# A change to a kernel

A Trainium2 kernel in raw Bass. Each change is traced through the code before it is run; then its result is given, and at the end why.

## The inputs

From the reference program:

~~~python
D_MODEL = 1024
BATCH = 1
SEQ = 2048
DEPTH = 1
CHUNK = 64
RET_HEADS = 4
RET_DK = 128
RET_DV = 128
GDN_HEADS = 4
GDN_DK = 128
GDN_DV = 128
CONV_WIDTH = 4
D_FF = 4 * D_MODEL
ROPE_BASE = 10000.0
NORM_EPS = 1e-6
RET_QK_W = RET_HEADS * RET_DK
RET_W = RET_HEADS * RET_DV
GDN_QK_W = GDN_HEADS * GDN_DK
GDN_W = GDN_HEADS * GDN_DV
MIX_W = RET_W + GDN_W
CONV_CH = 2 * GDN_QK_W + GDN_W
D_IN = 2 * RET_QK_W + 2 * RET_W + 2 * GDN_QK_W + 2 * GDN_W + 2 * GDN_HEADS
N_MOD = 6
kernel_name = "hybrid_retention_gdn_adaln_block"
_drawn_inputs = setup_inputs
def setup_inputs(seed: int = 0) -> dict:
    key = jax.random.key(seed)
    ks = jax.random.split(key, 20)
    f32 = jnp.float32
    nrm = lambda k, shape, s: jax.random.normal(k, shape, f32) * s
    dt = jnp.exp(jax.random.uniform(ks[7], (DEPTH, GDN_HEADS), f32, np.log(1e-3), np.log(1e-1)))
    return {
        "x": nrm(ks[0], (BATCH, SEQ, D_MODEL), 1.0),
        "c": nrm(ks[1], (BATCH, D_MODEL), 1.0),
        "ada_w": nrm(ks[2], (DEPTH, D_MODEL, N_MOD * D_MODEL), 0.5 * D_MODEL ** -0.5),
        "ada_b": nrm(ks[3], (DEPTH, N_MOD * D_MODEL), 0.02),
        "norm_mix_w": 1.0 + nrm(ks[4], (DEPTH, D_MODEL), 0.02),
        "w_in": nrm(ks[5], (DEPTH, D_MODEL, D_IN), D_MODEL ** -0.5),
        "conv_w": nrm(ks[6], (DEPTH, CONV_WIDTH, CONV_CH), CONV_WIDTH ** -0.5),
        "a_log": jnp.log(jax.random.uniform(ks[8], (DEPTH, GDN_HEADS), f32, 1.0, 16.0)),
        "dt_bias": dt + jnp.log(-jnp.expm1(-dt)),
        "ret_norm_w": 1.0 + nrm(ks[9], (DEPTH, RET_W), 0.02),
        "gdn_norm_w": 1.0 + nrm(ks[10], (DEPTH, GDN_DV), 0.02),
        "w_out": nrm(ks[11], (DEPTH, MIX_W, D_MODEL), MIX_W ** -0.5),
        "norm_mlp_w": 1.0 + nrm(ks[12], (DEPTH, D_MODEL), 0.02),
        "w_ff1": nrm(ks[13], (DEPTH, D_MODEL, D_FF), D_MODEL ** -0.5),
        "w_ff2": nrm(ks[14], (DEPTH, D_FF, D_MODEL), D_FF ** -0.5),
        "norm_final_w": 1.0 + nrm(ks[15], (D_MODEL,), 0.02),
    }
def setup_inputs(seed=0):
    import zlib
    import numpy as np
    out = dict(_drawn_inputs(seed))
    spreads = {}
    factors = {'norm_mix_w': 8.0,
     'a_log': 2.884,
     'ret_norm_w': 28.47,
     'gdn_norm_w': 27.304,
     'norm_mlp_w': 21.592,
     'norm_final_w': 7.884}
    for name, (base, spread) in spreads.items():
        noise = np.random.default_rng([zlib.crc32(name.encode()), seed]).standard_normal(out[name].shape)
        drawn = base * np.exp(spread * noise) if base else spread * noise
        out[name] = __import__('jax').numpy.asarray(drawn.astype(out[name].dtype))
    for name, factor in factors.items():
        out[name] = (out[name] * factor).astype(out[name].dtype)
    return out
~~~

## The kernel

This version passes the check below. Parts that the changes do not touch are left out, as marked.

~~~python
from contextlib import ExitStack
import numpy as np
import concourse.bass as bass
from concourse import mybir
ACT = mybir.ActivationFunctionType
ALU = mybir.AluOpType
AX = mybir.AxisListType
F32 = mybir.dt.float32
F32R = mybir.dt.float32r
P = 128
D = 1024
SEQ = 2048
NT = 512
NB = SEQ // NT
KT = D // P
HEADS = 4
SUB = NT // P
# ... lines 18 to 22 left out
HIST = TAPS - 1
UNIT = 8
GK, GQ, GV, RK, RQ, RV, RG, GZ = range(UNIT)
# ... lines 26 to 42 stand in the diff
unit_start conv_steps tanh_k tanh_q tanh_v tanh_rg tanh_gz y_k y_q y_v y_rg y_gz
swap_k swap_q rot_cos_k rot_sin_k rot_cos_q rot_sin_q rot_k rot_q
gstrict d_out gc_out d_exp gc_exp d_mask beta_d
# ... lines 46 to 53 left out
def build(nc, xT, w_all, w_gate, ada_w, c_col, ada_b, norms, par, masks, cos, sin, gate_par, out):
    ctx = ExitStack()
    with ctx:
        def sb(name, shape, dt=F32):
            return ctx.enter_context(nc.sbuf_tensor(name, shape, dt))
        S = {n: ctx.enter_context(nc.semaphore(n)) for n in SEMAPHORES}
        hT = sb("hT", [P, 2, KT, NT], F32R)
        mT = sb("mT", [P, 2, KT, NT], F32R)
        w2 = sb("w2", [P, 2, HALVES, 4 * P], F32R)
        raw = sb("raw", [P, NRAW, KT * P])
        x1 = sb("x1", [P, KT, NT])
# ... lines 65 to 67 left out
        mixing = sb("mixing", [P, 16, NT])
# ... lines 69 to 71 left out
        pg = sb("pg", [P, 3, HIST + NT])
        pr = sb("pr", [P, 5, NT])
        gts = sb("gts", [P, 2, NT])
# ... lines 75 to 80 stand in the diff
        para = sb("para", [P, HEADS, PAR])
        cur = sb("cur", [P, PAR])
        gb = sb("gb", [P, HEADS, 2 * SUB])
# ... lines 84 to 91 left out
        wg = sb("wg", [P, KT, 8])
        wgs = sb("wgs", [P, 2, KT, 8], F32R)
        ident, ones, upper, strict = (consts[:, i, :] for i in range(4))
        mod = ab[:, 0:48]
        A1, B1, GA, A2, B2, GM, WF = (ab[:, 48 + i * KT:48 + (i + 1) * KT] for i in range(7))
        ccol = ab[:, 104:112]
        adab = ab[:, 112:160]
        nrm = small[:, 0:24]
# ... lines 100 to 111 left out
        scol = small[:, 208:216]
        stmp = small[:, 216:224]
        acc = ctx.enter_context(nc.psum_tensor("acc", [P, 2, 512], F32))
        pm = ctx.enter_context(nc.psum_tensor("pm", [P, 6, 512], F32))
        bA, bB, bC, bD_, bE, bF = (pm[:, i, :] for i in range(6))
# ... lines 117 to 119 left out
        def by_sub(ap):
            return ap.rearrange("p (t c) -> p t c", t=SUB)
        def over_tokens(col4):
            return col4.unsqueeze(2).to_broadcast([P, SUB, P])
# ... lines 124 to 129 stand in the diff
            return UNIT + HEADS * UNIT * b + UNIT * u
        OUT0 = HEADS * UNIT
        FF0 = OUT0 + KT
        def norm_no(b, which):
# ... lines 134 to 149 stand in the diff
            e.dma_start(ab[:, 112:160], ada_b).then_inc(S["mod_par_in"], 16)
            e.dma_start(nrm, norms).then_inc(S["mod_par_in"], 16)
# ... lines 152 to 173 stand in the diff
                        load(quarter_of(b, 0) + q, i, q * 4 + i)
            for i in range(2):
                load(quarter_of(NB, 0), i, i)
        @block.tensor
        def _(e):
            def step(q, i, half, k, x, bank, first, last):
                local = 2 * i + half
                if k == 0:
                    e.wait_ge(S["w_lo"], 8 * q + local + 1)
                slot = local % HALVES
                whi = w2[:, 0, slot, k * P:(k + 1) * P]
                wlo = w2[:, 1, slot, k * P:(k + 1) * P]
                e.matmul(bank, whi, x[:, 0, :], start=first, stop=False)
# ... lines 187 to 195 stand in the diff
                e.wait_ge(S["diag_ready"], n + 1)
                e.matmul(bA, ones, dg, start=True, stop=True).then_inc(S["row_ready"], 1)
            def gate_columns(m, hn):
                e.wait_ge(S["h_lo"], KT * (hn + 1))
                for t in range(SUB):
                    o = bB[:, 32 + 8 * t:40 + 8 * t]
                    for k in range(KT):
                        hi, lo = hT[:, 0, k, t * P:(t + 1) * P], hT[:, 1, k, t * P:(t + 1) * P]
                        e.matmul(o, hi, wgs[:, 0, k, :], start=k == 0, stop=False)
                        e.matmul(o, hi, wgs[:, 1, k, :], start=False, stop=False)
                        mm = e.matmul(o, lo, wgs[:, 0, k, :], start=False, stop=k == KT - 1)
                mm.then_inc(S["gate_out"], 1)
            def four(bank, lhs, rhs):
                for t in range(SUB):
                    m = e.matmul(sub(bank, t), sub(lhs, t), sub(rhs, t), start=True, stop=True)
                return m
            def turn(bank, x):
# ... lines 213 to 225 stand in the diff
                        e.wait_ge(S["gstrict"], n + 1)
                        for t in range(SUB):
                            m = e.matmul(sub(bA, t), sub(gs, t), upper, start=True, stop=True)
# ... lines 229 to 304 left out
                    if s in range(47, 63, 4):
                        t = (s - 47) // 4
                        e.wait_ge(S["r_ready"], SUB * n + t + 1)
                        e.matmul(sub(bE, t), sub(U, t), rv_[:, 0, :], start=True, stop=True).then_inc(S["tr_out"], 1)
                    if s in range(49, 65, 4):
                        t = (s - 49) // 4
                        e.wait_ge(S["vnew_ready"], SUB * n + t + 1)
                        if t == 0:
                            e.wait_ge(S["kd_ready"], n + 1)
# ... lines 314 to 329 stand in the diff
            for s in range(UNIT * KT):
                i, k = s // KT, s % KT
# ... lines 332 to 346 stand in the diff
                for j in range(KT):
                    if j >= 2:
                        e.wait_ge(S["out_evac"], KT * b + j - 1)
# ... lines 350 to 355 stand in the diff
                        if i >= 2 or after == "ff1":
                            e.wait_ge(S["ff1_evac"], NG * FFG * b + FFG * g + i - 1)
                        elif after == "ff2":
                            e.wait_ge(S["ff2_evac"], 2 * NG * FFG * b + 2 * FFG * (g - 1) - 1 + i)
                        else:
                            e.wait_ge(S["out_evac"], KT * (b + 1))
                        for k in range(KT):
                            if after == "out" and i == 0:
                                e.wait_ge(S["h_lo"], KT * (2 + 2 * b) + k + 1)
                            step(q, i, k // 4, k % 4, mT[:, :, k, :], acc[:, i % 2, :], k == 0, k == KT - 1)
                def ff2(q, g, par, after):
                    e.wait_ge(S["hid_lo"], NG * FFG * b + FFG * (g + 1))
                    for o in range(2 * FFG):
                        if o >= 2 or after == "ff2":
                            e.wait_ge(S["ff2_evac"], 2 * NG * FFG * b + 2 * FFG * g + o - 1)
                        else:
                            e.wait_ge(S["ff1_evac"], NG * FFG * b + FFG * (g + 2) - 1 + o)
                        for k in range(FFG):
                            step(q, o // 2, o % 2, k, hid[:, par, :, k, :], acc[:, o % 2, :], k == 0, k == FFG - 1)
                ffq = quarter_of(b, FF0)
# ... lines 376 to 378 left out
                with e.Fori(0, ff_pairs) as r:
                    ff1(ffq + 3 + 4 * r, 2 * r + 2, 0, "ff2")
                    ff2(ffq + 4 + 4 * r, 2 * r + 1, 1, "ff1")
# ... lines 382 to 405 stand in the diff
                    e.wait_ge(S["xn_ready"], KT * hn + j + 1)
                    if j >= 2:
                        e.wait_ge(S["h_lo"], KT * hn + j - 1)
                    e.activation(io[:, 2 + j % 2, :], io[:, j % 2, :], ACT.Identity, scale=A[:, j:j + 1],
                                 bias=B[:, j:j + 1]).then_inc(S["hf_ready"], 1)
                    e.wait_ge(S["hf_ready"], KT * hn + j + 1)
                    e.activation(dst[:, 0, j, :], io[:, 2 + j % 2, :], ACT.Copy).then_inc(S["h_hi"], 1)
            def gate_exps(m):
                e.wait_ge(S["gate_steps"], GSTEPS * m + 3)
                e.activation(gu, gu, ACT.Exp, scale=-1.0).then_inc(S["gate_exp"], 1)
                e.activation(gbt, gbt, ACT.Exp, scale=-1.0).then_inc(S["gate_exp"], 1)
            def evac(n, q, i):
                e.wait_ge(S["w_used"], 8 * q + 2 * i + 2)
                if n is not None:
# ... lines 420 to 425 left out
                        e.wait_ge(S["rt_out"], n + 1)
                    else:
# ... lines 428 to 434 stand in the diff
                        hi(q, s // 4 + 3)
                    if s % 8 == 0 and s:
                        evac(n, q, s // 8 - 1)
# ... lines 438 to 443 stand in the diff
                        e.wait_ge(S["conv_steps"], 12 * n + 4)
                        e.activation(th, yk, ACT.Tanh, scale=0.5).then_inc(S["tanh_k"], 1)
                    if s == 4:
                        e.wait_ge(S["d_out"], n + 1)
                        e.activation(Dm, bA, ACT.Exp).then_inc(S["d_exp"], 1)
# ... lines 449 to 487 left out
                    if s in range(47, 63, 4):
# ... lines 489 to 492 left out
                        e.activation(rv_[:, 1, :], sub(bE, t), ACT.Copy,
                                     scale=cgb[:, SUB + t:SUB + t + 1]).then_inc(S["vnew_ready"], 1)
                evac(n, q, UNIT - 1)
                e.wait_ge(S["go_steps"], 6 * n + 2)
                e.activation(sqk, og, ACT.Square).then_inc(S["gsq"], 1)
            e.wait_ge(S["mod_par_in"], 64)
            e.activation(scol, ccol, ACT.Exp, scale=-1.0).then_inc(S["silu_c"], 1)
            e.activation(negA, gpar[:, 0:4], ACT.Exp).then_inc(S["silu_c"], 1)
            e.wait_ge(S["const_in"], 32)
            e.activation(wgs[:, 0, :, :], wg[:, :, :], ACT.Copy).then_inc(S["wg_split"], 1)
# ... lines 503 to 536 stand in the diff
                        f = NG * FFG * b + FFG * g + i
                        hi(q, 2 * i + 3)
                        hi(q, 2 * i + 4)
                        e.wait_ge(S["w_used"], 8 * q + 2 * i + 2)
                        if i >= 2:
                            e.wait_ge(S["ff1_evac"], f - 1)
                        e.activation(io[:, i % 2, :], acc[:, i % 2, :], ACT.Relu).then_inc(S["ff1_relu"], 1)
                        if i == 0:
                            e.wait_ge(S["w_used"], 8 * q)
                        e.wait_ge(S["ff1_evac"], f + 1)
                        e.activation(hid[:, par, 0, i, :], io[:, 2 + i % 2, :], ACT.Copy).then_inc(S["hid_hi"], 1)
                def ff2(q):
                    for i in range(FFG):
                        hi(q, 2 * i + 3)
                        hi(q, 2 * i + 4)
                ffq = quarter_of(b, FF0)
                ff1(ffq, 0, 0)
                ff1(ffq + 1, 1, 1)
                ff2(ffq + 2)
                with e.Fori(0, ff_pairs) as r:
                    ff1(ffq + 3 + 4 * r, 2 * r + 2, 0)
# ... lines 558 to 566 stand in the diff
            for q in OSEM:
                e.wait_ge(q, 32 * NB)
        @block.vector
        def _(e):
            one = 1.0
            def row_of(n):
                e.wait_ge(S["colsum_ready"], n + 1)
                e.tensor_scalar(ms, bB[:, 0:2 * SUB:2], 1.0 / D, EPS, ALU.mult, ALU.add).then_inc(S["ms_ready"], 1)
# ... lines 575 to 594 stand in the diff
                    ins.then_inc(S["gate_steps"], 1)
                    done[0] += 1
# ... lines 597 to 632 left out
            def unit_start(b, u, n):
                e.wait_ge(S["gates_done"], b + 1)
                e.wait_ge(S["proj_evac"], proj_of(b, u))
                e.wait_ge(S["state_kept"], 2 * n)
                e.wait_ge(S["mix_g"], 3 * n)
                e.tensor_scalar(cur[:, :], para[:, u, :], one, None, ALU.mult).then_inc(S["unit_start"], 1)
                e.tensor_scalar(cgb[:, :], gb[:, u, :], one, None, ALU.mult).then_inc(S["unit_start"], 1)
                e.tensor_scalar(Sr[:, :], states[:, 0, u, :], one, None, ALU.mult).then_inc(S["unit_start"], 1)
                e.tensor_scalar(Sg[:, :], states[:, 1, u, :], one, None, ALU.mult).then_inc(S["unit_start"], 1)
                h3 = hist[:, u, :].rearrange("p (a c) -> p a c", a=3)
                e.tensor_scalar(pg[:, :, 0:HIST], h3, one, None, ALU.mult).then_inc(S["unit_start"], 1)
                e.wait_ge(S["unit_start"], 6 * n + 5)
                e.tensor_scalar(h3, pg[:, :, NT:NT + HIST], one, None, ALU.mult).then_inc(S["unit_start"], 1)
                e.wait_ge(S["unit_start"], 6 * n + 6)
# ... lines 647 to 655 left out
            def rotate(n, i, swap, sin_, cos_, done):
# ... lines 657 to 660 left out
                e.tensor_tensor(rot[:, i, :], rot[:, i, :], swp, ALU.add).then_inc(done, 1)
            def mixed(n, sem, bank, w, gate, y, dst):
                e.scalar_tensor_tensor(out=y, in0=bank, scalar=w, in1=gate, op0=ALU.mult, op1=ALU.mult).then_inc(sem, 1)
                e.wait_ge(sem, 3 * n + 1)
# ... lines 665 to 672 stand in the diff
                        conv(n, GK, yk)
                    if s == 2:
# ... lines 675 to 793 left out
            e.memset(mhalf, -0.5).then_inc(S["host_consts"], 1)
            e.memset(states[:, :, :, :], 0.0).then_inc(S["host_consts"], 1)
            e.memset(hist[:, :, :], 0.0).then_inc(S["host_consts"], 1)
            e.wait_ge(S["silu_c"], 2)
            e.wait_ge(S["mod_par_in"], 64)
            e.tensor_scalar(negA, negA, -1.0, None, ALU.mult).then_inc(S["silu_v"], 1)
            e.tensor_scalar(scol, scol, one, None, ALU.add).then_inc(S["silu_v"], 1)
            e.wait_ge(S["silu_v"], 2)
            e.reciprocal(scol, scol).then_inc(S["silu_v"], 1)
# ... lines 803 to 853 stand in the diff
                        e.wait_ge(S["ff1_relu"], f + 1)
# ... lines 855 to 867 stand in the diff
                ff2(ffq + 2, 0)
                with e.Fori(0, ff_pairs) as r:
                    ff1(2 * r + 2)
# ... lines 871 to 878 stand in the diff
                    if j >= 4:
                        e.wait_ge(OSEM[j % 4], 16 * (2 * b + 1))
                    e.scalar_tensor_tensor(out=io[:, j % 4, :], in0=x1[:, j, :], scalar=WF[:, j:j + 1], in1=bA,
                                           op0=ALU.mult, op1=ALU.mult).then_inc(S["o_ready"], 1)
        @block.gpsimd
        def _(e):
# ... lines 885 to 891 stand in the diff
                e.tensor_tensor(rstd, ms, mhalf[:, 0:4], ALU.pow).then_inc(S["rstd_ready"], 1)
            def low_parts(hn, dst):
                for j in range(KT):
                    e.wait_ge(S["h_hi"], KT * hn + j + 1)
                    e.tensor_tensor(dst[:, 1, j, :], io[:, 2 + j % 2, :], dst[:, 0, j, :].bitcast(F32),
                                    ALU.subtract).then_inc(S["h_lo"], 1)
            def unit(b, n, q):
                e.wait_ge(S["w_used"], 8 * quarter_of(b, 0))
                for s in range(UNIT * KT):
                    if s % 4 == 0:
                        lo(q, s // 4 + 3)
                    if s == 0:
                        e.wait_ge(S["unit_start"], 6 * n + 6)
                        e.tensor_tensor(by_sub(gs), over_subs(strict), over_tokens(cgb[:, 0:SUB]), ALU.mult).then_inc(S["gstrict"], 1)
                        e.wait_ge(S["cs_in"], 32 + 32 * b)
                        e.tensor_tensor(rot[:, 0, :], pr[:, 0, :], cs[:, 0, :], ALU.mult).then_inc(S["rot_cos_k"], 1)
                    if s == 2:
                        e.tensor_tensor(rot[:, 1, :], pr[:, 1, :], cs[:, 0, :], ALU.mult).then_inc(S["rot_cos_q"], 1)
                    if s == 5:
                        e.wait_ge(S["d_exp"], n + 1)
                        e.tensor_tensor(by_sub(Dm), by_sub(Dm), over_subs(upper), ALU.mult).then_inc(S["d_mask"], 1)
                    if s == 7:
                        e.wait_ge(S["d_mask"], n + 1)
                        e.tensor_tensor(by_sub(bD), by_sub(Dm), over_tokens(cgb[:, SUB:2 * SUB]), ALU.mult).then_inc(S["beta_d"], 1)
                    if s == 12:
                        e.wait_ge(S["ss_steps"], 3 * n + 3)
                        e.tensor_tensor(nkq, ss, mhalf, ALU.pow).then_inc(S["nk_ready"], 1)
                    if s == 17:
                        e.wait_ge(S["lt_ready"], n + 1)
                        e.tensor_tensor(by_sub(Lm), by_sub(LT), over_subs(lmask[:, 0, :]), ALU.mult).then_inc(S["lvl_mask"], 1)
                    if 18 <= s <= 38 and s % 4 == 2:
                        l = (s - 18) // 4 + 1
                        if l == 1:
                            e.wait_ge(S["u_first"], n + 1)
                        else:
                            e.wait_ge(S["x_out"], (LEVELS - 1) * n + l - 1)
                        e.tensor_tensor(by_sub(Lm), by_sub(LT), over_subs(lmask[:, l, :]), ALU.mult).then_inc(S["lvl_mask"], 1)
                    if s == 33:
                        e.wait_ge(S["ro_steps"], 6 * n + 5)
                        e.tensor_tensor(rrs, rva, mhalf[:, 0:4], ALU.pow).then_inc(S["rpow"], 1)
                    if s == 41:
                        e.wait_ge(S["kt_out"], n + 1)
                        e.wait_ge(S["gc_exp"], n + 1)
# ... lines 935 to 941 stand in the diff
            rms_power(0)
            low_parts(0, hT)
            for i in range(UNIT):
# ... lines 945 to 953 stand in the diff
                    lo(quarter_of(b, OUT0), j + 3)
                rms_power(norm_no(b, 1))
                low_parts(2 + 2 * b, mT)
                def ff1(q, g, par):
                    for i in range(FFG):
                        lo(q, 2 * i + 3)
                        lo(q, 2 * i + 4)
                        e.wait_ge(S["hid_hi"], NG * FFG * b + FFG * g + i + 1)
                        e.tensor_tensor(hid[:, par, 1, i, :], io[:, 2 + i % 2, :], hid[:, par, 0, i, :].bitcast(F32),
                                        ALU.subtract).then_inc(S["hid_lo"], 1)
                def ff2(q):
                    for i in range(2 * FFG):
                        lo(q, i + 3)
                ffq = quarter_of(b, FF0)
# ... lines 968 to 977 left out
def constants():
    r = np.arange(P)
    f = np.float32
    masks = np.zeros((P, 4 + LEVELS, P), f)
# ... lines 982 to 1005 left out
def layout(x, c, ada_w, ada_b, norm_mix_w, w_in, conv_w, a_log, dt_bias, ret_norm_w, gdn_norm_w, w_out,
           norm_mlp_w, w_ff1, w_ff2, norm_final_w):
    masks, cos, sin, par = constants()
# ... lines 1009 to 1012 left out
    w_in, w_out, w1, w2 = w_in[0], w_out[0], w_ff1[0], w_ff2[0]
    first = {RQ: 0, RK: 512, RV: 1024, RG: 1536, GQ: 2048, GK: 2560, GV: 3072, GZ: 3584}
    stream = []
    for u in (1, 2, 3, 0):
        for i in range(UNIT):
            at = first[i] + u * P
# ... lines 1019 to 1021 left out
    def ff1(g):
        for i in range(FFG):
            at = (g * FFG + i) * P
            stream.append(tile(w1[:, at:at + P]))
    def ff2(g):
        rows = w2[g * FFG * P:(g + 1) * FFG * P].reshape(FFG, P, KT, P)
        for i in range(FFG):
            part = rows[:, :, 2 * i:2 * i + 2, :]
            stream.append(part.transpose(1, 2, 0, 3).reshape(P, KT * P))
# ... lines 1031 to 1038 left out
        for slot, which in ((GK, 1), (GQ, 0), (GV, 2)):
# ... lines 1040 to 1071 left out
~~~

## The check

Each version is built for the chip and then run in the instruction-level simulator with its race detector on. The run must end, and the outputs must be finite and agree with the reference within bounds. A version can fail by a data race, a semaphore race, a deadlock, NaN or inf, wrong values, a read of memory that it has not written, or a refusal by the build. The simulator fills memory that was never written with NaN and refuses most reads of bytes that still belong to an earlier tile.

## Change 1, to the kernel above

~~~diff
--- before.py
+++ after.py
@@ -26,17 +26,17 @@
 FFG = 4
 NG = FF // P // FFG
 TILES_PER_BLOCK = HEADS * UNIT + KT + NG * 2 * FFG
-NRAW = 4
+NRAW = 2
 HALVES = 4
 LEVELS = 7
 PAR_MASK = 32
 PAR = PAR_MASK + P
 (C_RETW, C_GDNW, C_QDEC, C_KDEC, C_SDEC) = range(12, 17)
 SEMAPHORES = """
-const_in cs_in par_in mod_par_in host_consts
-raw0 raw1 raw2 raw3 w_hi w_lo w_used
-ada0 ada1 ada2 silu_c ada_sums mod_cols mod_ready
-sq_ready sq_added colsum_ready ms_ready rstd_ready diag_ready row_ready xn_ready
+const_in lmask_in cs_in par_in mod_par_in host_consts
+raw0 raw1 w_hi w_lo w_used
+ada0 ada1 ada2 ada3 silu_c ada_sums mod_cols mod_ready
+sq_ready sq_added colsum_ready ms_ready rstd_ready diag_ready row_ready row_kept xn_ready
 hf_ready h_hi h_lo
 wg_split gate_out gate_steps gate_exp
 proj_evac out_evac ff1_relu ff1_evac hid_hi hid_lo ff2_evac
@@ -75,6 +75,7 @@
         rot = sb("rot", [P, 2, NT])
         rs = sb("rs", [P, 3, NT])
         io = sb("io", [P, 4, NT])
+        row1 = sb("row1", [P, NT])
         cs = sb("cs", [P, 2, NT])
         consts = sb("consts", [P, 4, P])
         lmask = sb("lmask", [P, LEVELS, P])
@@ -124,6 +125,7 @@
         def over_subs(m):
             return m.unsqueeze(1).to_broadcast([P, SUB, P])
         sqrow, dg = th, swp
+        sqrow_last = mixing[:, 0, :]
         def tile_of(b, phase_tile):
             return UNIT + TILES_PER_BLOCK * b + phase_tile
         def proj_of(b, u):
@@ -134,16 +136,19 @@
             return 1 + 3 * b + which
         OUT0 = HEADS * UNIT
         FF0 = OUT0 + KT
-        RAWSEM = (S["raw0"], S["raw1"], S["raw2"], S["raw3"])
-        ADASEM = (S["ada0"], S["ada1"], S["ada2"])
+        RAWSEM = (S["raw0"], S["raw1"])
+        ADASEM = (S["ada0"], S["ada1"], S["ada2"], S["ada3"])
+        ada_at = [k % 4 for k in range(KT)] + [k % 3 for k in range(2 * KT)]
+        ada_turn = [ada_at[:k].count(ada_at[k]) for k in range(3 * KT)]
         OSEM = (S["o_dma0"], S["o_dma1"], S["o_dma2"], S["o_dma3"])
         GSTEPS = 19
         ff_pairs = NG // 2 - 1
         def quarter_of(b, t):
             return (UNIT + t) // 4 + (TILES_PER_BLOCK // 4) * b
         def ada_slot(k):
-            return mixing[:, 4 * (k % 3):4 * (k % 3) + 4, :].rearrange("p a n -> p (a n)")
-        ada_acc = mixing[:, 12:16, :].rearrange("p a n -> p (a n)")
+            at = 4 * ada_at[k]
+            return mixing[:, at:at + 4, :].rearrange("p a n -> p (a n)")
+        ada_acc = [x.rearrange("p a n -> p (a n)") for x in (io[:, :, :], x1[:, 0:4, :], x1[:, 4:8, :])]
         @block.sync
         def _(e):
             e.dma_start(ab[:, 104:112], c_col).then_inc(S["mod_par_in"], 16)
@@ -152,22 +157,28 @@
             e.dma_start(gpar, gate_par).then_inc(S["mod_par_in"], 16)
             e.dma_start(consts[:, :, :], masks[:, 0:4, :]).then_inc(S["const_in"], 16)
             e.dma_start(wg[:, :, :], w_gate).then_inc(S["const_in"], 16)
+            def load(q, i, index, wait=True):
+                if wait:
+                    e.wait_ge(S["w_lo"], 8 * q + 2 * (i - NRAW) + 2)
+                e.dma_start(raw[:, i % NRAW, :], w_all[index]).then_inc(RAWSEM[i % NRAW], 16)
             for k in range(3 * KT):
-                if k >= 3:
-                    e.wait_ge(S["ada_sums"], k - 2)
-                e.dma_start(ada_slot(k), ada_w[k // KT, k % KT]).then_inc(ADASEM[k % 3], 16)
+                if ada_turn[k]:
+                    before = max(j for j in range(k) if ada_at[j] == ada_at[k])
+                    e.wait_ge(S["ada_sums"], before + 1)
+                e.dma_start(ada_slot(k), ada_w[k // KT, k % KT]).then_inc(ADASEM[ada_at[k]], 16)
                 if k == 3:
+                    load(0, 0, (HEADS - 1) * UNIT, wait=False)
+                    load(0, 1, (HEADS - 1) * UNIT + 1, wait=False)
                     e.dma_start(x1[:, :, :], xT[0]).then_inc(S["x1_in"], 16)
-                    e.dma_start(lmask[:, :, :], masks[:, 4:4 + LEVELS, :]).then_inc(S["const_in"], 16)
+                    e.dma_start(lmask[:, :, :], masks[:, 4:4 + LEVELS, :]).then_inc(S["lmask_in"], 16)
                     e.dma_start(para[:, :, :], par).then_inc(S["par_in"], 16)
                     e.dma_start(cs[:, 0, :], cos[0]).then_inc(S["cs_in"], 16)
                     e.dma_start(cs[:, 1, :], sin[0]).then_inc(S["cs_in"], 16)
-            def load(q, i, index, wait=True):
-                if wait:
-                    e.wait_ge(S["w_lo"], 8 * q + 2 * i + 2 - 8)
-                e.dma_start(raw[:, i, :], w_all[index]).then_inc(RAWSEM[i], 16)
-            for i in range(UNIT):
-                load(i // 4, i % 4, (HEADS - 1) * UNIT + i, wait=i >= 4)
+                if k in (10, 13, 16, 19):
+                    i = 2 + (k - 10) // 3
+                    load(i // 4, i % 4, (HEADS - 1) * UNIT + i)
+            for i in range(6, UNIT):
+                load(i // 4, i % 4, (HEADS - 1) * UNIT + i)
             with e.Fori(0, NB) as b:
                 with e.Fori(0, TILES_PER_BLOCK // 4) as q:
                     for i in range(4):
@@ -187,9 +198,8 @@
                 e.matmul(bank, whi, x[:, 1, :], start=False, stop=False)
                 m = e.matmul(bank, wlo, x[:, 0, :], start=False, stop=last)
                 return m.then_inc(S["w_used"], 1) if k == 3 else m
-            def stats(n):
+            def stats(n, sqrow=sqrow):
                 e.wait_ge(S["sq_added"], (KT - 1) * (n + 1))
-                e.wait_ge(S["x1_in"], 16)
                 for t in range(SUB):
                     m = e.matmul(bB[:, 2 * t:2 * t + 2], sub(sqrow, t), ones[:, 0:2], start=True, stop=True)
                 m.then_inc(S["colsum_ready"], 1)
@@ -213,13 +223,15 @@
                 for t in range(SUB):
                     m = e.transpose(sub(bank, t), sub(x, t), ident)
                 return m
-            def unit(b, u, n, q, pt):
+            def unit(b, u, n, q, pt, new_h=False):
                 e.wait_ge(S["proj_evac"], pt)
                 e.wait_ge(S["ff2_evac"], 2 * NG * FFG * b)
                 for s in range(UNIT * KT):
                     i, k = s // KT, s % KT
                     if k == 0 and i >= 2:
                         e.wait_ge(S["proj_evac"], pt + i - 1)
+                    if new_h and i == 0:
+                        e.wait_ge(S["h_lo"], KT * (1 + 2 * b) + k + 1)
                     step(q + i // 4, i % 4, k // 4, k % 4, hT[:, :, k, :], acc[:, i % 2, :],
                              k == 0, k == KT - 1)
                     if s == 3:
@@ -314,16 +326,19 @@
                             e.wait_ge(S["ro_steps"], 6 * n + 6)
                         e.matmul(sub(bD_, t), sub(knat, t), rv_[:, 1, :], start=True, stop=True).then_inc(S["upd_out"], 1)
                         e.matmul(sub(bA, t), sub(attn, t), rv_[:, 1, :], start=True, stop=True).then_inc(S["o2_out"], 1)
+                if new_h:
+                    e.wait_ge(S["r_ready"], SUB * (n + 1))
+                    gate_columns(b + 1, 1 + 2 * b)
                 e.wait_ge(S["go_steps"], 6 * n + 6)
                 turn(bE, og).then_inc(S["go_t"], 1)
             e.wait_ge(S["const_in"], 32)
-            for g in range(3):
+            def mod_columns(g, bank):
                 e.wait_ge(S["ada_sums"], KT * (g + 1))
                 for j in range(16):
-                    m = e.matmul(bA[:, 2 * (16 * g + j):2 * (16 * g + j) + 2], ada_acc[:, j * P:(j + 1) * P],
+                    m = e.matmul(bank[:, 2 * (16 * g + j):2 * (16 * g + j) + 2], ada_acc[g][:, j * P:(j + 1) * P],
                                  ones[:, 0:2], start=True, stop=True)
                 m.then_inc(S["mod_cols"], 1)
-            e.wait_ge(S["mod_ready"], 1)
+            mod_columns(0, bC)
             stats(0)
             e.wait_ge(S["wg_split"], 2)
             gate_columns(0, 0)
@@ -332,15 +347,21 @@
                 if k == 0 and i >= 2:
                     e.wait_ge(S["proj_evac"], i - 1)
                 step(i // 4, i % 4, k // 4, k % 4, hT[:, :, k, :], acc[:, i % 2, :], k == 0, k == KT - 1)
+            mod_columns(1, bC)
+            mod_columns(2, bC)
+            e.wait_ge(S["mod_ready"], 2)
             e.wait_ge(S["par_in"], 16)
-            e.wait_ge(S["const_in"], 48)
+            e.wait_ge(S["const_in"], 32)
+            e.wait_ge(S["lmask_in"], 16)
             with e.Fori(0, NB) as b:
-                with e.Fori(0, HEADS - 1) as u:
+                with e.Fori(0, HEADS - 2) as u:
                     unit(b, u, b * HEADS + u, quarter_of(b, 0) + u * (UNIT // 4), proj_of(b, u))
-                e.wait_ge(S["mix_g"], 3 * (HEADS * b + HEADS - 1))
+                e.wait_ge(S["mix_g"], 3 * (HEADS * b + HEADS - 2))
                 stats(norm_no(b, 0))
-                gate_columns(b + 1, 1 + 2 * b)
-                unit(b, HEADS - 1, b * HEADS + HEADS - 1, quarter_of(b, (HEADS - 1) * UNIT), proj_of(b, HEADS - 1))
+                e.wait_ge(S["row_kept"], b + 1)
+                unit(b, HEADS - 2, b * HEADS + HEADS - 2, quarter_of(b, (HEADS - 2) * UNIT), proj_of(b, HEADS - 2))
+                unit(b, HEADS - 1, b * HEADS + HEADS - 1, quarter_of(b, (HEADS - 1) * UNIT), proj_of(b, HEADS - 1),
+                     new_h=True)
                 e.wait_ge(S["mix_r"], 3 * HEADS * (b + 1))
                 e.wait_ge(S["mix_g"], 3 * HEADS * (b + 1))
                 e.wait_ge(S["proj_evac"], proj_of(b, HEADS))
@@ -350,6 +371,7 @@
                     for k in range(KT):
                         step(quarter_of(b, OUT0) + j // 4, j % 4, k // 4, k % 4, mT[:, :, k, :],
                                  acc[:, j % 2, :], k == 0, k == KT - 1)
+                e.wait_ge(S["gates_done"], b + 2)
                 stats(norm_no(b, 1))
                 def ff1(q, g, par, after):
                     for i in range(FFG):
@@ -382,24 +404,24 @@
                     ff1(ffq + 5 + 4 * r, 2 * r + 3, 1, "ff2")
                     ff2(ffq + 6 + 4 * r, 2 * r + 2, 0, "ff1")
                 ff2(ffq + 2 * NG - 1, NG - 1, 1, "ff2")
-                stats(norm_no(b, 2))
+                stats(norm_no(b, 2), sqrow_last)
         @block.scalar
         def _(e):
             def hi(q, local):
                 tile = local // 2
-                e.wait_ge(RAWSEM[tile % 4], 16 * (q + tile // 4 + 1))
+                e.wait_ge(RAWSEM[tile % NRAW], 16 * (2 * q + tile // NRAW + 1))
                 if not isinstance(q, int) or 8 * q + local >= HALVES:
                     e.wait_ge(S["w_used"], 8 * q + local - HALVES + 1)
-                e.activation(w2[:, 0, local % HALVES, :], raw[:, tile % 4, local % 2 * NT:(local % 2 + 1) * NT],
+                e.activation(w2[:, 0, local % HALVES, :], raw[:, tile % NRAW, local % 2 * NT:(local % 2 + 1) * NT],
                              ACT.Copy).then_inc(S["w_hi"], 1)
-            def squares(n, b):
+            def io_written(b):
                 for q in OSEM:
                     e.wait_ge(q, 32 * b)
-                for j in range(KT):
-                    if j >= 3:
-                        e.wait_ge(S["sq_added"], (KT - 1) * n + j - 2)
-                    dst = sqrow if j == 0 else io[:, j % 2, :]
-                    e.activation(dst, x1[:, j, :], ACT.Square).then_inc(S["sq_ready"], 1)
+            def square(n, j, sqrow=sqrow):
+                if j >= 3:
+                    e.wait_ge(S["sq_added"], (KT - 1) * n + j - 2)
+                dst = sqrow if j == 0 else io[:, j % 2, :]
+                e.activation(dst, x1[:, j, :], ACT.Square).then_inc(S["sq_ready"], 1)
             def modulated(hn, dst, A, B, used, count):
                 e.wait_ge(used, count)
                 for j in range(KT):
@@ -428,7 +450,7 @@
                         e.wait_ge(S["y_rg"] if i == RG else S["y_gz"], n + 1)
                 dst = pg[:, i, HIST:HIST + NT] if i < 3 else pr[:, i - 3, :]
                 e.activation(dst, acc[:, i % 2, :], ACT.Copy).then_inc(S["proj_evac"], 1)
-            def unit(b, n, q, pt):
+            def unit(b, n, q, pt, rows=0):
                 e.wait_ge(S["w_used"], 8 * quarter_of(b, 0))
                 for s in range(UNIT * KT):
                     if s % 4 == 0:
@@ -438,6 +460,8 @@
                     if s == 1:
                         e.wait_ge(S["proj_evac"], pt)
                         e.wait_ge(S["ro_steps"], 6 * n)
+                        if rows:
+                            e.wait_ge(S["row_kept"], b + 1)
                         e.activation(swp[0:64, :], pr[64:128, 0, :], ACT.Copy).then_inc(S["swap_k"], 1)
                         e.activation(swp[64:128, :], pr[0:64, 0, :], ACT.Copy).then_inc(S["swap_k"], 1)
                     if s == 2:
@@ -503,34 +527,43 @@
             for h in range(3):
                 hi(0, h)
             e.wait_ge(S["x1_in"], 16)
-            e.wait_ge(S["mod_ready"], 1)
-            squares(0, 0)
+            e.wait_ge(S["mod_cols"], 1)
+            for j in range(KT):
+                square(0, j)
             modulated(0, hT, A1, B1, S["mod_ready"], 1)
-            gate_exps(0)
             for i in range(UNIT):
                 hi(0, 2 * i + 3)
                 hi(0, 2 * i + 4)
                 evac(None, 0, i)
+                if i == 0:
+                    gate_exps(0)
             with e.Fori(0, NB) as b:
                 e.wait_ge(S["o_ready"], KT * b)
+                e.wait_ge(S["mod_cols"], 3)
                 e.dma_start(x1[:, :, :], xT[(b + 1) % NB]).then_inc(S["x1_in"], 16)
-                with e.Fori(0, HEADS - 1) as u:
+                with e.Fori(0, HEADS - 2) as u:
                     unit(b, b * HEADS + u, quarter_of(b, 0) + u * (UNIT // 4), proj_of(b, u))
                 e.wait_ge(S["x1_in"], 32 + 32 * b)
-                squares(norm_no(b, 0), b)
+                io_written(b)
+                for j in range(KT):
+                    square(norm_no(b, 0), j)
+                unit(b, b * HEADS + HEADS - 2, quarter_of(b, (HEADS - 2) * UNIT), proj_of(b, HEADS - 2), rows=1)
                 modulated(1 + 2 * b, hT, A1, B1, S["w_used"], 8 * quarter_of(b, (HEADS - 1) * UNIT))
                 e.wait_ge(S["xn_ready"], KT * (2 + 2 * b))
                 e.dma_start(x1[:, :, :], xT[b]).then_inc(S["x1_in"], 16)
+                unit(b, b * HEADS + HEADS - 1, quarter_of(b, (HEADS - 1) * UNIT), proj_of(b, HEADS - 1))
                 gate_exps(b + 1)
-                unit(b, b * HEADS + HEADS - 1, quarter_of(b, (HEADS - 1) * UNIT), proj_of(b, HEADS - 1))
                 e.wait_ge(S["rot_q"], HEADS * (b + 1))
                 e.dma_start(cs[:, 0, :], cos[(b + 1) % NB]).then_inc(S["cs_in"], 16)
                 e.dma_start(cs[:, 1, :], sin[(b + 1) % NB]).then_inc(S["cs_in"], 16)
                 for j in range(KT):
                     hi(quarter_of(b, OUT0), 2 * j + 3)
+                    if j:
+                        e.wait_ge(S["out_evac"], KT * b + j)
+                        square(norm_no(b, 1), j - 1)
                     hi(quarter_of(b, OUT0), 2 * j + 4)
                 e.wait_ge(S["out_evac"], KT * (b + 1))
-                squares(norm_no(b, 1), b)
+                square(norm_no(b, 1), KT - 1)
                 modulated(2 + 2 * b, mT, A2, B2, S["w_used"], 8 * quarter_of(b, FF0))
                 def ff1(q, g, par):
                     for i in range(FFG):
@@ -558,9 +591,13 @@
                     ff2(ffq + 4 + 4 * r)
                     ff1(ffq + 5 + 4 * r, 2 * r + 3, 1)
                     ff2(ffq + 6 + 4 * r)
-                ff2(ffq + 2 * NG - 1)
+                for o in range(KT):
+                    hi(ffq + 2 * NG - 1, o + 3)
+                    if o:
+                        e.wait_ge(S["ff2_evac"], 2 * NG * FFG * (b + 1) - KT + o)
+                        square(norm_no(b, 2), o - 1, sqrow_last)
                 e.wait_ge(S["ff2_evac"], 2 * NG * FFG * (b + 1))
-                squares(norm_no(b, 2), b)
+                square(norm_no(b, 2), KT - 1, sqrow_last)
                 for j in range(KT):
                     e.wait_ge(S["o_ready"], KT * b + j + 1)
                     e.dma_start(out[b, :, j, :], io[:, j % 4, :]).then_inc(OSEM[j % 4], 16)
@@ -575,20 +612,17 @@
                 e.wait_ge(S["rstd_ready"], n + 1)
                 e.tensor_tensor(by_sub(dg), over_subs(ident), over_tokens(rstd), ALU.mult).then_inc(S["diag_ready"], 1)
                 e.wait_ge(S["row_ready"], n + 1)
-            def sum_squares(n):
-                for j in range(1, KT):
-                    e.wait_ge(S["sq_ready"], KT * n + j + 1)
-                    if j > 1:
-                        e.wait_ge(S["sq_added"], (KT - 1) * n + j - 1)
-                    e.tensor_tensor(sqrow, sqrow, io[:, j % 2, :], ALU.add).then_inc(S["sq_added"], 1)
-            def normed(n, hn):
-                sum_squares(n)
-                row_of(n)
+            def add_square(n, j, sqrow=sqrow):
+                e.wait_ge(S["sq_ready"], KT * n + j + 1)
+                if j > 1:
+                    e.wait_ge(S["sq_added"], (KT - 1) * n + j - 1)
+                e.tensor_tensor(sqrow, sqrow, io[:, j % 2, :], ALU.add).then_inc(S["sq_added"], 1)
+            def normed(n, hn, row):
                 e.wait_ge(S["sq_added"], (KT - 1) * (n + 1))
                 for j in range(KT):
                     if j >= 2:
                         e.wait_ge(S["hf_ready"], KT * hn + j - 1)
-                    e.tensor_tensor(io[:, j % 2, :], x1[:, j, :], bA, ALU.mult).then_inc(S["xn_ready"], 1)
+                    e.tensor_tensor(io[:, j % 2, :], x1[:, j, :], row, ALU.mult).then_inc(S["xn_ready"], 1)
             def gates(m):
                 done = [0]
                 def go(ins):
@@ -665,8 +699,7 @@
                 e.tensor_scalar(dst(0), y, one, None, ALU.mult).then_inc(sem, 1)
                 e.wait_ge(sem, 3 * n + 2)
                 e.tensor_tensor(dst(1), y, dst(0).bitcast(F32), ALU.subtract).then_inc(sem, 1)
-            def unit(b, u, n, first):
-                first()
+            def unit(b, u, n):
                 for s in range(UNIT * KT):
                     if s == 0:
                         e.wait_ge(S["cs_in"], 32 + 32 * b)
@@ -803,51 +836,74 @@
             e.wait_ge(S["silu_v"], 3)
             e.tensor_tensor(scol, scol, ccol, ALU.mult).then_inc(S["silu_v"], 1)
             e.wait_ge(S["silu_v"], 4)
-            for k in range(3 * KT):
-                j = k % KT
-                e.wait_ge(ADASEM[k % 3], 16 * (k // 3 + 1))
-                if j == 0:
-                    if k:
-                        e.wait_ge(S["mod_cols"], k // KT)
-                    ins = e.tensor_scalar(ada_acc, ada_slot(k), scol[:, 0:1], None, ALU.mult)
-                else:
-                    e.wait_ge(S["ada_sums"], k)
-                    ins = e.scalar_tensor_tensor(out=ada_acc, in0=ada_slot(k), scalar=scol[:, j:j + 1], in1=ada_acc,
-                                                 op0=ALU.mult, op1=ALU.add)
-                ins.then_inc(S["ada_sums"], 1)
-            e.wait_ge(S["mod_cols"], 3)
-            e.tensor_tensor(mod, bA[:, 0:96:2], adab, ALU.add).then_inc(S["mod_steps"], 1)
+            def ada_sum(g):
+                for j in range(KT):
+                    k = KT * g + j
+                    e.wait_ge(ADASEM[ada_at[k]], 16 * (ada_turn[k] + 1))
+                    if j == 0:
+                        ins = e.tensor_scalar(ada_acc[g], ada_slot(k), scol[:, 0:1], None, ALU.mult)
+                    else:
+                        e.wait_ge(S["ada_sums"], k)
+                        ins = e.scalar_tensor_tensor(out=ada_acc[g], in0=ada_slot(k), scalar=scol[:, j:j + 1],
+                                                     in1=ada_acc[g], op0=ALU.mult, op1=ALU.add)
+                    ins.then_inc(S["ada_sums"], 1)
+            ada_sum(0)
+            e.wait_ge(S["mod_cols"], 1)
+            e.tensor_tensor(mod[:, 0:16], bC[:, 0:32:2], adab[:, 0:16], ALU.add).then_inc(S["mod_steps"], 1)
             e.wait_ge(S["mod_steps"], 1)
             e.tensor_copy(B1, mod[:, 0:8]).then_inc(S["mod_steps"], 1)
+            e.scalar_tensor_tensor(out=A1, in0=mod[:, 8:16], scalar=one, in1=nrm[:, 0:8], op0=ALU.add,
+                                   op1=ALU.mult).then_inc(S["mod_steps"], 1)
+            e.wait_ge(S["mod_steps"], 3)
+            e.wait_ge(S["host_consts"], 3)
+            e.wait_ge(S["wg_split"], 1)
+            e.tensor_tensor(wgs[:, 1, :, :], wg[:, :, :], wgs[:, 0, :, :].bitcast(F32), ALU.subtract).then_inc(S["wg_split"], 1)
+            e.sem_inc(S["mod_ready"], 1)
+            e.wait_ge(S["x1_in"], 16)
+            for j in range(1, KT):
+                add_square(0, j)
+            row_of(0)
+            normed(0, 0, bA)
+            e.wait_ge(S["xn_ready"], KT)
+            gates(0)
+            ada_sum(1)
+            ada_sum(2)
+            e.wait_ge(S["mod_cols"], 3)
+            e.tensor_tensor(mod[:, 16:48], bC[:, 32:96:2], adab[:, 16:48], ALU.add).then_inc(S["mod_steps"], 1)
+            e.wait_ge(S["mod_steps"], 4)
             e.tensor_copy(GA, mod[:, 16:24]).then_inc(S["mod_steps"], 1)
             e.tensor_copy(B2, mod[:, 24:32]).then_inc(S["mod_steps"], 1)
             e.tensor_copy(GM, mod[:, 40:48]).then_inc(S["mod_steps"], 1)
             e.tensor_copy(WF, nrm[:, 16:24]).then_inc(S["mod_steps"], 1)
-            e.scalar_tensor_tensor(out=A1, in0=mod[:, 8:16], scalar=one, in1=nrm[:, 0:8], op0=ALU.add,
-                                   op1=ALU.mult).then_inc(S["mod_steps"], 1)
             e.scalar_tensor_tensor(out=A2, in0=mod[:, 32:40], scalar=one, in1=nrm[:, 8:16], op0=ALU.add,
                                    op1=ALU.mult).then_inc(S["mod_steps"], 1)
-            e.wait_ge(S["mod_steps"], 8)
-            e.wait_ge(S["host_consts"], 3)
-            e.wait_ge(S["wg_split"], 1)
-            e.tensor_tensor(wgs[:, 1, :, :], wg[:, :, :], wgs[:, 0, :, :].bitcast(F32), ALU.subtract).then_inc(S["wg_split"], 1)
+            e.wait_ge(S["mod_steps"], 9)
             e.sem_inc(S["mod_ready"], 1)
-            normed(0, 0)
-            gates(0)
             with e.Fori(0, NB) as b:
-                with e.Fori(0, HEADS - 1) as u:
-                    unit(b, u, b * HEADS + u, lambda: unit_start(b, u, b * HEADS + u))
-                def last_start():
-                    unit_start(b, HEADS - 1, b * HEADS + HEADS - 1)
-                    normed(norm_no(b, 0), 1 + 2 * b)
-                    gates(b + 1)
-                unit(b, HEADS - 1, b * HEADS + HEADS - 1, last_start)
+                with e.Fori(0, HEADS - 2) as u:
+                    unit_start(b, u, b * HEADS + u)
+                    unit(b, u, b * HEADS + u)
+                for j in range(1, KT):
+                    add_square(norm_no(b, 0), j)
+                row_of(norm_no(b, 0))
+                e.tensor_copy(row1[:, :], bA).then_inc(S["row_kept"], 1)
+                unit_start(b, HEADS - 2, b * HEADS + HEADS - 2)
+                unit(b, HEADS - 2, b * HEADS + HEADS - 2)
+                unit_start(b, HEADS - 1, b * HEADS + HEADS - 1)
+                e.wait_ge(S["row_kept"], b + 1)
+                normed(norm_no(b, 0), 1 + 2 * b, row1[:, :])
+                unit(b, HEADS - 1, b * HEADS + HEADS - 1)
+                gates(b + 1)
                 e.wait_ge(S["x1_in"], 48 + 32 * b)
                 for j in range(KT):
                     e.wait_ge(S["w_used"], 8 * quarter_of(b, OUT0) + 2 * j + 2)
                     e.scalar_tensor_tensor(out=x1[:, j, :], in0=acc[:, j % 2, :], scalar=GA[:, j:j + 1],
                                            in1=x1[:, j, :], op0=ALU.mult, op1=ALU.add).then_inc(S["out_evac"], 1)
-                normed(norm_no(b, 1), 2 + 2 * b)
+                    if j >= 2:
+                        add_square(norm_no(b, 1), j - 1)
+                add_square(norm_no(b, 1), KT - 1)
+                row_of(norm_no(b, 1))
+                normed(norm_no(b, 1), 2 + 2 * b, bA)
                 def ff1(g):
                     for i in range(FFG):
                         f = NG * FFG * b + FFG * g + i
@@ -855,13 +911,15 @@
                         e.wait_ge(S["hid_lo"], f - 1 if i >= 2 else NG * FFG * b + FFG * g)
                         e.scalar_tensor_tensor(out=io[:, 2 + i % 2, :], in0=acc[:, i % 2, :], scalar=0.0,
                                                in1=io[:, i % 2, :], op0=ALU.max, op1=ALU.mult).then_inc(S["ff1_evac"], 1)
-                def ff2(q, g):
+                def ff2(q, g, squares=False):
                     for o in range(2 * FFG):
                         f = 2 * NG * FFG * b + 2 * FFG * g + o
                         e.wait_ge(S["w_used"], 8 * q + o + 1)
                         e.wait_ge(S["ff2_evac"], f)
                         e.scalar_tensor_tensor(out=x1[:, o, :], in0=acc[:, o % 2, :], scalar=GM[:, o:o + 1],
                                                in1=x1[:, o, :], op0=ALU.mult, op1=ALU.add).then_inc(S["ff2_evac"], 1)
+                        if squares and o >= 2:
+                            add_square(norm_no(b, 2), o - 1, sqrow_last)
                 ffq = quarter_of(b, FF0)
                 ff1(0)
                 ff1(1)
@@ -871,8 +929,8 @@
                     ff2(ffq + 4 + 4 * r, 2 * r + 1)
                     ff1(2 * r + 3)
                     ff2(ffq + 6 + 4 * r, 2 * r + 2)
-                ff2(ffq + 2 * NG - 1, NG - 1)
-                sum_squares(norm_no(b, 2))
+                ff2(ffq + 2 * NG - 1, NG - 1, squares=True)
+                add_square(norm_no(b, 2), KT - 1, sqrow_last)
                 row_of(norm_no(b, 2))
                 e.wait_ge(S["sq_added"], (KT - 1) * (norm_no(b, 2) + 1))
                 for j in range(KT):
@@ -885,7 +943,7 @@
             def lo(q, local):
                 tile = local // 2
                 e.wait_ge(S["w_hi"], 8 * q + local + 1)
-                e.tensor_tensor(w2[:, 1, local % HALVES, :], raw[:, tile % 4, local % 2 * NT:(local % 2 + 1) * NT],
+                e.tensor_tensor(w2[:, 1, local % HALVES, :], raw[:, tile % NRAW, local % 2 * NT:(local % 2 + 1) * NT],
                                 w2[:, 0, local % HALVES, :].bitcast(F32), ALU.subtract).then_inc(S["w_lo"], 1)
             def rms_power(n):
                 e.wait_ge(S["ms_ready"], n + 1)
@@ -935,7 +993,8 @@
                         e.tensor_tensor(by_sub(knat), by_sub(knat), over_tokens(eg[:, 4:8]), ALU.mult).then_inc(S["kd_ready"], 1)
                 e.wait_ge(S["gvar"], n + 1)
                 e.tensor_tensor(grs, gtm, mhalf[:, 0:4], ALU.pow).then_inc(S["gpow"], 1)
-            e.wait_ge(S["const_in"], 48)
+            e.wait_ge(S["const_in"], 32)
+            e.wait_ge(S["lmask_in"], 16)
             e.wait_ge(S["host_consts"], 3)
             for h in range(3):
                 lo(0, h)
@@ -945,9 +1004,10 @@
                 lo(0, 2 * i + 3)
                 lo(0, 2 * i + 4)
             with e.Fori(0, NB) as b:
-                with e.Fori(0, HEADS - 1) as u:
+                with e.Fori(0, HEADS - 2) as u:
                     unit(b, b * HEADS + u, quarter_of(b, 0) + u * (UNIT // 4))
                 rms_power(norm_no(b, 0))
+                unit(b, b * HEADS + HEADS - 2, quarter_of(b, (HEADS - 2) * UNIT))
                 low_parts(1 + 2 * b, hT)
                 unit(b, b * HEADS + HEADS - 1, quarter_of(b, (HEADS - 1) * UNIT))
                 for j in range(2 * KT):
~~~

### Trace

1. The hunks, in order.
 - Constants and semaphores: `NRAW` 4 to 2; `raw2`/`raw3` go; `lmask_in`, `ada3`, `row_kept` come.
 - SBUF: `raw` loses 8 KiB per partition and `row1` adds 2 KiB. `sqrow_last` is `mixing[:, 0, :]`.
 - ada: four slots in `mixing`, then three; sums go to `io` and the two halves of `x1`.
 - Sync: `load` gets a new wait, and weight loads move between ada loads.
 - PE: `mod_columns` in bC; `stats` loses a wait; the norm of the next block moves ahead of unit 2; `gate_columns` moves to the end of unit 3 (`new_h`).
 - ScalarE: `hi` uses two slots; squares interleave with the out and last ff2 phases; `gate_exps` moves.
 - VectorE: `add_square`, `normed(..., row)`, three-part `ada_sum`, `row1` copy, `gates` after unit 3.
 - GpSimd: `lo` slots, new `lmask_in` wait, unit 2 between `rms_power` and `low_parts`.

2. Raw ring. Tile T = 4q+i waits for `w_lo` at `8*q + 2*(i - NRAW) + 2` = 2(T-2)+2. T=2 gives 2, T=5 gives 8, T=6 gives 10, and the first loop tile T=8 (q=2, i=0) gives 14. Each says both halves of T-2 are subtracted, and `lo` itself follows `w_hi`, so both readers are done. `hi` waits `16 * (2*q + tile//NRAW + 1)`: T=8 gives 80, the fifth load of slot 0. One load is in flight per semaphore, as the Trainium skill's DMA page requires. The slot reuse closes.

3. Can the shorter ring deadlock a unit? `hi` at s prepares half h = s/4+3 and for even h needs `lo` of half h-3, which GpSimd issues at s-12. The PE step for half s/4 already needs `w_lo` from GpSimd's s-12 position, and `hi` already waits for `w_used` h-3, meaning PE half s/4-1. The new dependency reaches to about the same position as the existing chain. No new cycle.

4. Sync start. `ada_at` is 0,1,2,3,0,1,2,3 then 0,1,2 repeating. k=8, 9, 10 wait for `ada_sums` 5, 6, 7, all inside `ada_sum(0)`. k=11 has before=8 and waits for 9, which comes only after `gates(0)`. `gates(0)` needs `gate_exps(0)`, which ScalarE issues after `hi(0, 3)`, `hi(0, 4)` and evac 0; half 4 is tile 2, loaded at k=10, before k=11. At k=13 `load` i=3 needs `w_lo` 4, from `lo(0, 3)`. At k=16 i=4 needs 6, from halves 4 and 5 of tile 2. At k=19 i=5 needs 8, from tile 3. None of these awaits a later ada load. ADASEM turns run 0,1,2,... per slot with one load in flight.

5. Who owns the ada sums' bytes? `ada_acc[0]` is `io`; ScalarE waits for `mod_cols` 1 before its first square writes `io`. `ada_acc[1]` and `[2]` are `x1`, holding xT[0]. VectorE starts `ada_sum(1)` after `normed(0, 0, bA)` and the wait `xn_ready` KT; ScalarE's squares of `x1` are covered by `sq_ready`. The reload of `x1` waits for `mod_cols` 3, so PE has read both sums. Slot 3 is last filled by k=7 and consumed by sum 8. Where `th` and `swp` lie is left out; slots 0 to 2 alone are filled during the first norm.

6. bC. Columns 0:32 are written, then read after `mod_cols` 1. PE writes 32:96 only after `ada_sums` 16 and 24, and those follow the first read on VectorE, which also waited on `mod_steps`. The last read precedes `mod_ready` 2, awaited by PE before any unit. `mod_steps` counts: 1, then 3, then 4, then 4+5 = 9. All match.

7. Norm for the next block. Squares follow unit 1; PE waits `mix_g` 3(4b+2), runs `stats`, and VectorE copies bA to `row1` after `row_ready`. PE waits `row_kept` b+1 before unit 2 reuses bA. ScalarE waits the same at s==1 before overwriting `swp`, and its write of `th` at s==2 comes later still. `normed(..., row1)` waits `row_kept` itself, answering the Trainium skill's warning about same-engine reads after writes on VectorE. `x1` stays xT[b+1] until `xn_ready` KT*(2+2b).

8. hT. `modulated` waits `w_used` at quarter_of(b, 24), so units 0 to 2 have used the old block. PE in unit 3 waits `h_lo` KT*(1+2b)+k+1 per k during i==0; i≥1 follows. VectorE runs `unit_start(3)`, `normed`, then the unit; `unit_start` needs evacs from ScalarE's unit 2, which precedes `modulated`. No loop.

9. `gate_columns` at the end of unit 3 writes bB. Could bB still be read? It waits `r_ready` SUB*(n+1); the unit's bB readers lie in lines left out, so nothing printed shows a conflict. `gates` then reads, and `stats(norm_no(b, 1))` waits `gates_done` b+2 before rewriting bB. `gb` is overwritten after unit 3 copied its `cgb`, and `gate_exps` follows ScalarE's unit, so neither waits on the other early.

10. Out phase. ScalarE j=2: `hi` 7 needs `w_used` of tiles 0 and 1, then `out_evac` 2, square 1. VectorE evacuates 2, then `add_square` 1. Before evac m+2 VectorE needs at most square m, which needs PE tile m and evac m. Last trip: square 7 waits `out_evac` KT*(b+1), and seven additions are counted. `io` 0 and 1 were released by `hf_ready`.

11. Last ff2. Square o-1 waits `ff2_evac` total-8+o; o=1 means evac 0 of the last group. `mixing[:, 0, :]` is first overwritten then. If `hid` shares `mixing` (its declaration is left out), tile 0 would be parity 0, whose last ff2 finished before the parity-1 group. PE passes `sqrow_last` to `stats`, VectorE adds into the same row, 6 in the loop plus 1. `hi(…, 10)` is tile 5, the second tile ahead, supplied by the final two loads.

12. Remaining checks. `const_in` now totals 32 (masks, wg) and each wait is 32; `lmask_in` is awaited by GpSimd and PE. `mod_ready` 2 covers A2 and B2 through PE and `w_used`. `tensor_copy` from bA to `row1` takes one PSUM input, legal on VectorE. SBUF shrinks by 6 KiB.

13. The riskiest new access is the reuse of `x1` and `io` as ada sums, closed by `e.wait_ge(S["mod_cols"], 3)` and `mod_cols` 1; next is bB in unit 3, guarded by `r_ready` with its readers unseen. No fault follows from the printed lines, so the forecast is a pass.

Verdict before the run: it passes the check (chance of passing: 83 in 100).

### Result

The version passed the check.

## Why change 1 passed

A near version failed with a semaphore race:

~~~text
SemaphoreRace: SP (I-65) increments semaphore 100:const_in from 32 to 48 and is not ordered after Activation (I-3906)'s wait for it >= 32, which can be met by SP (I-56) (incremented it to 16), SP (I-57) (incremented it to 32) and also by SP (I-57) (incremented it to 32) and this update: on hardware the wait may pass after either.
~~~

From that version to this one (the hunks that bear on the fault; 11 others are left out):

~~~diff
--- before.py
+++ after.py
@@ -34,5 +34,5 @@
 (C_RETW, C_GDNW, C_QDEC, C_KDEC, C_SDEC) = range(12, 17)
 SEMAPHORES = """
-const_in cs_in par_in mod_par_in host_consts
+const_in lmask_in cs_in par_in mod_par_in host_consts
 raw0 raw1 w_hi w_lo w_used
 ada0 ada1 ada2 ada3 silu_c ada_sums mod_cols mod_ready
@@ -170,10 +171,10 @@
                     load(0, 1, (HEADS - 1) * UNIT + 1, wait=False)
                     e.dma_start(x1[:, :, :], xT[0]).then_inc(S["x1_in"], 16)
-                    e.dma_start(lmask[:, :, :], masks[:, 4:4 + LEVELS, :]).then_inc(S["const_in"], 16)
+                    e.dma_start(lmask[:, :, :], masks[:, 4:4 + LEVELS, :]).then_inc(S["lmask_in"], 16)
                     e.dma_start(para[:, :, :], par).then_inc(S["par_in"], 16)
                     e.dma_start(cs[:, 0, :], cos[0]).then_inc(S["cs_in"], 16)
                     e.dma_start(cs[:, 1, :], sin[0]).then_inc(S["cs_in"], 16)
-                if k in (14, 17, 20, 23):
-                    i = 2 + (k - 14) // 3
+                if k in (10, 13, 16, 19):
+                    i = 2 + (k - 10) // 3
                     load(i // 4, i % 4, (HEADS - 1) * UNIT + i)
             for i in range(6, UNIT):
@@ -351,5 +352,6 @@
             e.wait_ge(S["mod_ready"], 2)
             e.wait_ge(S["par_in"], 16)
-            e.wait_ge(S["const_in"], 48)
+            e.wait_ge(S["const_in"], 32)
+            e.wait_ge(S["lmask_in"], 16)
             with e.Fori(0, NB) as b:
                 with e.Fori(0, HEADS - 2) as u:
@@ -990,5 +994,6 @@
                 e.wait_ge(S["gvar"], n + 1)
                 e.tensor_tensor(grs, gtm, mhalf[:, 0:4], ALU.pow).then_inc(S["gpow"], 1)
-            e.wait_ge(S["const_in"], 48)
+            e.wait_ge(S["const_in"], 32)
+            e.wait_ge(S["lmask_in"], 16)
             e.wait_ge(S["host_consts"], 3)
             for h in range(3):
~~~

The weakest place is `const_in`. Formerly `k >= 3` put a wait for `ada_sums` 1 ahead of the k=3 ada load, so also of the lmask load. With four slots `ada_turn[3]` is 0, so lmask goes out with nothing awaited since the masks and wg loads.

The near version still sent it to `const_in`. Its message has SP I-65 raise the count "from 32 to 48" unordered with Activation's wait for 32, which I-57 plus that update could also meet. Only masks, wg and lmask raised `const_in`, in that order, so I-56 is masks, I-57 is wg and I-65, the rise to 48, is lmask.

This version gives lmask its own `.then_inc(S["lmask_in"], 16)`: `const_in` ends at 32, so only masks and wg together meet a wait for 32, and PE and GpSimd await `lmask_in` separately. The rule comes from the message; the Trainium skill's DMA page agrees that DMAs sharing a semaphore can fill a count early.

What protected the old kernel is likely the `ada_sums` 1 wait: the first ada load's full count, by the skill's strongly ordered semaphore writes, follows earlier writes on the same DMA engines. That is an inference, not run. On a chip the near version could read part of wg early; not run.

The trace in hindsight. The forecast was right. Step 12 decided it: "`const_in` now totals 32 (masks, wg) and each wait is 32", which recounts as two increments of 16. It did not say that lmask had lost the `ada_sums` wait, and step 13 ranked the reuse of `x1` and `io` above it.

Recounted: the `load` waits 2, 4, 6, 8, 10 and 14, the ada waits 5, 6, 7 and 9, `mod_steps` 9, and 6 KiB less SBUF.

Steps 5, 9 and 11 rested partly on left-out lines: where `th` and `swp` lie, who reads bB in unit 3, and whether `hid` shares `mixing`. The pass settles these for the simulator only.

To carry over. When a change drops a wait from a DMA stream, check each later load that shares a semaphore with earlier ones: a partial-count wait elsewhere is sound only if each later increment is ordered after that wait or after the increments that it counts.
